# A change to a kernel

A Trainium2 kernel in raw Bass. Each change is traced through the code before it is run; then its result is given, and at the end why.

## The inputs

From the reference program:

~~~python
D_MODEL = 1024
BATCH = 1
SEQ = 1024
DEPTH = 1
DEC_BATCH = 8
DEC_SEQ = 1
PAST_LEN = 4096
PAGE_SIZE = 128
H_A = 4
DK_A = 32
DV_A = 2 * DK_A
W_A = H_A * DV_A
Q_BLOCK = 128
D_LRU = D_MODEL // 2
N_LRU_BLOCKS = 8
LRU_BLOCK = D_LRU // N_LRU_BLOCKS
CONV_W = 4
LRU_C = 8.0
H_C = 4
DH_C = 64
W_C = H_C * DH_C
DIL_PATTERNS = ((128, 1), (512, 4), (2048, 16))
MAX_WINDOW = 2048
D_MIX = W_A + D_LRU + W_C
SPLIT_SIZES = (W_A, W_A, W_A, W_A, D_LRU, D_LRU, W_C, W_C, W_C, W_C)
D_IN = sum(SPLIT_SIZES)
RMS_EPS = 1e-6
kernel_name = "hymba_diffattn_rglru_dilated_step"
_drawn_inputs = setup_inputs
def setup_inputs(seed: int = 0) -> dict:
    key = jax.random.key(seed)
    ks = jax.random.split(key, 26)
    n_pages = PAST_LEN // PAGE_SIZE
    n_used = DEC_BATCH * n_pages
    n_pool = n_used + max(1, n_used // 4)
    w_buf = min(MAX_WINDOW, PAST_LEN)
    page_table = jax.random.permutation(ks[0], n_pool)[:n_used].reshape(DEC_BATCH, n_pages).astype(jnp.int32)
    u = jax.random.uniform(ks[1], (DEPTH, D_LRU), jnp.float32, 0.9, 0.999)
    a0 = u ** (1.0 / LRU_C)
    lru_lambda = jnp.log(a0) - jnp.log1p(-a0)
    return {
        "x_prompt": _normal(ks[2], (BATCH, SEQ, D_MODEL)),
        "x_sample": _normal(ks[3], (DEC_BATCH, DEC_SEQ, D_MODEL)),
        "cache_a_k": _normal(ks[4], (DEPTH, n_pool, PAGE_SIZE, H_A, 2 * DK_A)),
        "cache_a_v": _normal(ks[5], (DEPTH, n_pool, PAGE_SIZE, H_A, DV_A)),
        "state_conv": _normal(ks[6], (DEPTH, DEC_BATCH, CONV_W - 1, D_LRU)),
        "state_lru": _normal(ks[7], (DEPTH, DEC_BATCH, D_LRU), 0.5),
        "cache_c_k": _normal(ks[8], (DEPTH, DEC_BATCH, w_buf, H_C, DH_C)),
        "cache_c_v": _normal(ks[9], (DEPTH, DEC_BATCH, w_buf, H_C, DH_C)),
        "page_table": page_table,
        "ln_pre": 1.0 + _normal(ks[10], (DEPTH, D_MODEL), 0.05),
        "ln_post": 1.0 + _normal(ks[11], (DEPTH, D_MODEL), 0.05),
        "w_in": _normal(ks[12], (DEPTH, D_MODEL, D_IN), D_MODEL ** -0.5),
        "w_out": _normal(ks[13], (DEPTH, D_MIX, D_MODEL), D_MIX ** -0.5),
        "lam_q1": _normal(ks[14], (DEPTH, DK_A), 0.1),
        "lam_k1": _normal(ks[15], (DEPTH, DK_A), 0.1),
        "lam_q2": _normal(ks[16], (DEPTH, DK_A), 0.1),
        "lam_k2": _normal(ks[17], (DEPTH, DK_A), 0.1),
        "subln_g": 1.0 + _normal(ks[18], (DEPTH, DV_A), 0.05),
        "conv_w": _normal(ks[19], (DEPTH, CONV_W, D_LRU), CONV_W ** -0.5),
        "conv_b": _normal(ks[20], (DEPTH, D_LRU), 0.01),
        "w_rgate": _normal(ks[21], (DEPTH, N_LRU_BLOCKS, LRU_BLOCK, LRU_BLOCK), LRU_BLOCK ** -0.5),
        "b_rgate": _normal(ks[22], (DEPTH, D_LRU), 0.01),
        "w_igate": _normal(ks[23], (DEPTH, N_LRU_BLOCKS, LRU_BLOCK, LRU_BLOCK), LRU_BLOCK ** -0.5),
        "b_igate": _normal(ks[24], (DEPTH, D_LRU), 0.01),
        "lru_lambda": lru_lambda,
    }
def setup_inputs(seed=0):
    import zlib
    import numpy as np
    out = dict(_drawn_inputs(seed))
    spreads = {}
    factors = {'lam_q1': 3.442,
     'lam_k1': 8.0,
     'lam_q2': 8.0,
     'lam_k2': 5.517,
     'b_rgate': 22.058,
     'b_igate': 8.0}
    for name, (base, spread) in spreads.items():
        noise = np.random.default_rng([zlib.crc32(name.encode()), seed]).standard_normal(out[name].shape)
        drawn = base * np.exp(spread * noise) if base else spread * noise
        out[name] = __import__('jax').numpy.asarray(drawn.astype(out[name].dtype))
    for name, factor in factors.items():
        out[name] = (out[name] * factor).astype(out[name].dtype)
    return out
~~~

## The kernel

This version passes the check below. Parts that the changes do not touch are left out, as marked.

~~~python
from contextlib import ExitStack
import concourse.bass as bass
from concourse import mybir
P = 128
S = 1024
NB = 8
SW = S + NB
D = 1024
KT = D // P
HA, DKA = 4, 32
HC, DHC = 4, 64
HCA = 2 * HA
# ... lines 13 to 21 left out
EPS = 1e-6
# ... lines 23 to 30 left out
TILES = [("qa0", 0), ("qa1", 128), ("ka0", 256), ("ka1", 384), ("va0", 512), ("va1", 640),
         ("vc0", 2560), ("vc1", 2688), ("qc0", 2048), ("qc1", 2176), ("kc0", 2304), ("kc1", 2432),
# ... lines 33 to 38 left out
KEPT = ["qa0", "qa1", "qc0", "qc1", "ka0", "ka1", "kc0", "kc1", "xb0", "xb1", "xb2", "xb3"]
# ... lines 40 to 42 left out
MIX = ["qa0", "qa1", "xb0", "xb1", "xb2", "xb3", "qc0", "qc1"]
# ... lines 44 to 75 left out
TURNS = [j for j in JOBS if j[1] == "turn"]
assert len(JOB_AT) == len(JOBS)
NQ = S // P
# ... lines 79 to 88 stand in the diff
assert PSTEPS + 2 * S_TAIL > max(PICK_AT) and S_MIXL < min(YS_AT)
ITEMS = []
for _u in range(-1, NU):
    if _u + 1 < NU:
        if UNITS[_u + 1][0] < HA:
            ITEMS += [("s", _u + 1, c) for c in range(2)]
        elif _u % 2:
            ITEMS += [("s", _u + 1, 0), ("s", _u + 2, 0)]
    for _i in range(4):
        if _u - 2 - _i in LRU_AT:
# ... lines 99 to 106 stand in the diff
    wide = it[0] == "norm" or (it[0] == "s" and UNITS[it[1]][1] >= 4)
    return [2 * (i % 2), 2 * (i % 2) + 1] if wide else [2 * (i % 2) + i // 2 % 2]
BEFORE = {it: sorted({max(j for j in range(ITEM_NO[it]) if b in banks_of(ITEMS[j])) for b in banks_of(it)
# ... lines 110 to 116 stand in the diff
GROUP_NO = {x: i for i, x in enumerate(GROUPS)}
def build(nc, a, o):
    with ExitStack() as ctx:
        def sem(name):
            return ctx.enter_context(nc.semaphore(name))
        top = [0]
        def at(name, shape, dt=F32):
            size = 4
            for n in shape[1:]:
                size *= n
            size = -(-size // 32) * 32
            t = nc.alloc_sbuf_tensor_at(name, shape, dt, offset=top[0])
            top[0] += size
            return t
# ... lines 131 to 139 left out
        v_a = at("v_a", [P, NQ, W_BR])
        E = [at(f"E{i}", [P, S]) for i in range(4)]
        T = [at(f"T{i}", [P, S]) for i in range(2)]
        PT = [at(f"PT{i}", [P, NQ, P]) for i in range(4)]
# ... lines 144 to 156 left out
        TMP = [at(f"TMP{i}", [P, SW]) for i in range(4)]
# ... lines 158 to 193 left out
        tile_of = {n: at(n, [P, SW]) for n in KEPT}
        xb_base = p_base + 8 * 4 * SW
        nat_base = top[0]
        nat = [at(f"nat{i}", [P, NQ, P]) for i in range(2)]
# ... lines 198 to 209 left out
        v_c = at("v_c", [P, NQ, W_BR])
        wo_raw = [tile_of[f"kc{i}"][:, 0:D] for i in range(2)]
# ... lines 212 to 238 left out
        index = at("index", [P, NB], U32)
# ... lines 240 to 243 left out
        neglam = at("neglam", [P, 1])
        rs = at("rs", [P, 2 * NQ])
        eps = at("eps", [P, 1])
# ... lines 247 to 250 left out
        gsub = at("gsub", [P, 1])
        c4 = at("c4", [P, 4])
# ... lines 253 to 259 stand in the diff
        top[0] -= 4 * 6 * DKA
        w1 = at("w1", [P, 12, 32])
# ... lines 262 to 332 left out
        acc_zero = sem("acc_zero")
        split_done = sem("split_done")
# ... lines 335 to 340 stand in the diff
        pt_out = sem("pt_out")
        attended, core_out = sem("attended"), sem("core_out")
        conv_done, lru_a, lru_om, lru_rt = sem("conv_done"), sem("lru_a"), sem("lru_om"), sem("lru_rt")
        lru_h, lru_mix = sem("lru_h"), sem("lru_mix")
        lru_sq = sem("lru_sq")
        lru_xi, lru_in, lru_last = sem("lru_xi"), sem("lru_in"), sem("lru_last")
        sq_done, nrm_done = sem("sq_done"), sem("nrm_done")
        mix_c = sem("mix_c")
        smix = sem("smix")
        tail_out = sem("tail_out")
        s_conv, ys_part = sem("s_conv"), sem("ys_part")
        sxh_done, sxl_done, ys_out = sem("sxh_done"), sem("sxl_done"), sem("ys_out")
        s_dve, s_act, s_pe = sem("s_dve"), sem("s_act"), sem("s_pe")
# ... lines 354 to 360 left out
        X_ORDER = Y_ORDER = [NQ] + list(range(NQ))
# ... lines 362 to 365 left out
        def kind(t):
            n = NAMES[t]
            return "gate" if n[0] == "g" else ("v" if n[0] == "v" else "kept")
        def gate_no(t, c):
            return 3 * sum(kind(i) == "gate" for i in range(t)) + c + 1
        def slot_of(name):
            return PASSING.index(name) % 3
        def passing_free(eng, name):
            i = PASSING.index(name)
            if i >= 3:
                before = PASSING[i - 3]
                if before[0] == "v":
                    eng.wait_ge(job, JOB_NO["turn", before, 1] + 1)
                else:
                    n = sum(slot_of(g) == slot_of(before) for g in GATES[:GATE_AT[before] + 1])
                    eng.wait_ge(gate_out[slot_of(before)], 16 * n)
        def dest(t):
            n = NAMES[t]
            return tile_of[n] if n in tile_of else passing[slot_of(n)]
        EARLY_MIX = 2
# ... lines 386 to 398 stand in the diff
            b = banks_of(it)
            return flat[:, b[0] * 512:(b[-1] + 1) * 512]
        ALL_CHUNKS = 3 * NT
        NGATE = 3 * len(GATES)
        def stage1_over(eng):
            eng.wait_ge(proj, ALL_CHUNKS)
            eng.wait_ge(evac, ALL_CHUNKS)
            eng.wait_ge(gated, NGATE)
            eng.wait_ge(job_out, len(JOBS))
        def gates_stored(eng):
            for i in range(3):
                eng.wait_ge(gate_out[i], 16 * sum(slot_of(g) == i for g in GATES))
        def a_tail(eng):
            eng.wait_ge(res_done, NB)
            eng.wait_ge(res_c_done, NB)
# ... lines 414 to 417 left out
        def _(sp):
# ... lines 419 to 422 left out
            def load_x(i):
# ... lines 424 to 426 left out
                src = x_d[s * P:(s + 1) * P, :] if s < NQ else xs_d
                n = P if s < NQ else NB
# ... lines 429 to 446 left out
            for i in range(3, NQ + 1):
# ... lines 448 to 479 left out
            for step in range(PSTEPS + 8):
# ... lines 481 to 542 left out
                if kt == 1 and t >= 1 and t - 1 < NT and kind(t - 1) == "gate":
# ... lines 544 to 557 left out
            for u in range(NU + 1):
# ... lines 559 to 566 left out
                if u - 11 in LRU_AT:
                    f = LRU_AT[u - 11]
                    sp.wait_ge(lru_in, f + 1)
                    sp.dma_start(TMP[1][:], gate_d[GATE_AT[f"gb{f}"]]).then_inc(gate_in, 16)
                    sp.wait_ge(lru_last, f + 1)
                    sp.dma_start(lr_p[0, 0, f * P:(f + 1) * P].unsqueeze(1), w1[:, 10, f:f + 1],
                                 allow_slow_non_contiguous=True).then_inc(misc_out, 16)
                if u in NORM_AT:
                    p = NORM_AT[u]
# ... lines 576 to 579 left out
                    sp.dma_start(TMP[2][:], gate_d[GATE_AT[f"ga{p}"]]).then_inc(norm_gate_in, 16)
                if u == MIX_C_AT - 4:
                    sp.wait_ge(lru_h, 4)
                    sp.dma_start(TMP[3][:], gate_d[GATE_AT["gc0"]]).then_inc(c_gate_in[0], 16)
                if u - 4 in NORM_AT and NORM_AT[u - 4] == 1:
                    sp.wait_ge(scored, ITEM_NO["ms", 1, 0] + 1)
                    sp.dma_start(TMP[0][:], gate_d[GATE_AT["gc1"]]).then_inc(c_gate_in[1], 16)
            sp.wait_ge(mix_c, 1)
            sp.dma_start(g_post[:], a["ln_post"][0].partition_broadcast(P)).then_inc(gpost_in, 16)
            for f in range(4):
                sp.dma_start(lr_s[0].rearrange("b (f p) -> f p b", p=P)[f], w1[:, 11, NB * f:NB * (f + 1)],
                             allow_slow_non_contiguous=True).then_inc(misc_out, 16)
            sp.wait_ge(ml_done, 6)
            def load_res(i):
# ... lines 594 to 596 left out
                src = x_d[s * P:(s + 1) * P, :] if s < NQ else xs_d
                sp.dma_start(x_res[i % 2][0:P if s < NQ else NB, :], src).then_inc(res_in[i % 2], 16)
            load_res(0)
            load_res(1)
            for i, s in enumerate(Y_ORDER):
                sp.wait_ge(y_add, i + 1)
                n = P if s < NQ else NB
                dst = y_p[s * P:(s + 1) * P, :] if s < NQ else y_s
                sp.dma_start(dst, y_sb[i % 2][0:n, :]).then_inc(y_out[i % 2], 16)
                if i + 2 <= NQ:
# ... lines 607 to 614 left out
        def _(pool):
            n_link = [0]
            def link(ins):
                n_link[0] += 1
                ins.then_inc(pool_link, 1)
                pool.wait_ge(pool_link, n_link[0])
# ... lines 621 to 626 left out
            def load_k(n):
# ... lines 628 to 630 left out
                pool.indirect_dma_start(kbuf[n % 3][:].rearrange("p s d -> p (s d)"), None, ck,
                                        bass.IndirectOffsetOnAxis(ap=index[:, b:b + 1], axis=0),
                                        element_offset=c * CH * W_BR).then_inc(k_in[n % 3], 16)
            def load_v(m):
# ... lines 635 to 637 left out
                pool.indirect_dma_start(vbuf[m % 3][:].rearrange("p s d -> p (s d)"), None, cv,
                                        bass.IndirectOffsetOnAxis(ap=index[:, b:b + 1], axis=0),
# ... lines 640 to 656 left out
            def split_pair(p, i):
# ... lines 658 to 666 left out
                if p >= 2 and i == 0:
                    pool.wait_ge(scored, pair_scored(p - 2))
                src = tile_of[(("qa0", "qa1", "qc0", "qc1"), ("ka0", "ka1", "kc0", "kc1"))[i // 2][p]][:, 0:S]
# ... lines 670 to 676 left out
            for step in range(PSTEPS):
# ... lines 678 to 681 left out
                if step in SPLIT_AT:
                    split_pair(0, SPLIT_AT.index(step))
            for u in range(NU):
# ... lines 685 to 688 left out
                if u - 5 in LRU_AT:
                    f = LRU_AT[u - 5]
                    pool.wait_ge(lru_a, 2 * f + 1)
                    pool.tensor_tensor(tile_of[f"xb{f}"][:, 0:S], TMP[3][:, 0:S], TMP[3][:, 0:S], ALU.mult)\
                        .then_inc(lru_sq, 1)
                if u - 9 in LRU_AT:
# ... lines 695 to 697 left out
                    pool.tensor_tensor(TMP[2][:, 0:S], TMP[2][:, 0:S], TMP[1][:, 0:S], ALU.mult).then_inc(lru_in, 1)
                if u - 12 in LRU_AT:
                    f = LRU_AT[u - 12]
                    h = tile_of[f"xb{f}"]
                    pool.wait_ge(lru_last, f + 1)
                    pool.wait_ge(gate_in, 16 * (f + 1))
                    pool.tensor_tensor(h[:, 0:S], h[:, 0:S], TMP[1][:, 0:S], ALU.mult).then_inc(lru_mix, 1)
                if u in NORM_AT:
                    p = NORM_AT[u]
                    t = tile_of[f"qa{p}"]
                    pool.wait_ge(core_out, NQ * (p + 1))
# ... lines 709 to 711 left out
                    pool.tensor_tensor(TMP[0][:, 0:S], t[:, 0:S], t[:, 0:S], ALU.mult).then_inc(sq_done, 1)
                if u in WO_AT:
                    k = WO_AT[u]
                    pool.wait_ge(woh_done, k + 1)
                    pool.tensor_tensor(wo[k][:, 1, :], wo_raw[k % 2], wo[k][:, 0, :].bitcast(F32), ALU.subtract)\
# ... lines 717 to 723 stand in the diff
        def _(act):
            n_link = [0]
            def link(ins):
                n_link[0] += 1
                ins.then_inc(act_link, 1)
                act.wait_ge(act_link, n_link[0])
# ... lines 730 to 734 left out
            def x_high(i):
                s = X_ORDER[i]
                w = P if s < NQ else NB
# ... lines 738 to 743 left out
            for i, s in enumerate(X_ORDER):
                n = P if s < NQ else NB
# ... lines 746 to 748 left out
                act.activation(xn[i % 2][0:n, :], xraw[i % 3][0:n, :], ACT.Square, accum_out=ss[0:n, i:i + 1])\
                    .then_inc(squares, 1)
                act.wait_ge(squares, i + 1)
                act.activation(rstd[0:n, i:i + 1], ss[0:n, i:i + 1], ACT.Sqrt, bias=eps[0:n, 0:1], scale=1.0 / D)\
# ... lines 753 to 760 left out
            x_high(NQ)
            def evacuate(t):
# ... lines 763 to 767 left out
                for c in range(3):
                    act.wait_ge(proj, 3 * t + c + 1)
                    src = ps[:, bank_of(t, c), 0:CW]
                    ins = act.activation(d[:, c * CW:(c + 1) * CW], src, ACT.Tanh if k == "gate" else ACT.Copy,
                                         scale=0.5 if k == "gate" else 1.0)
                    if c == 2 and k != "gate":
# ... lines 774 to 846 left out
            for step in range(PSTEPS + 8):
# ... lines 848 to 874 left out
                if step == S_ROOT:
                    act.wait_ge(s_lru, 3)
                    act.activation(w1[:, 5, :], w1[:, 5, :], ACT.Sqrt).then_inc(s_lru_act, 1)
            def exps(u):
                h, q = UNITS[u]
                w = (q + 1) * P
                for c in range(2 if h < HA else 1):
                    k = SCORE_NO["s", u, c]
# ... lines 883 to 892 stand in the diff
                    nb = min(4, q + 1 - 4 * g)
                    i = GROUP_NO[u, g]
# ... lines 895 to 900 left out
            def core_evac(n):
                p, q = divmod(n, NQ)
                act.wait_ge(attended, n + 1)
                d = tile_of[("qa0", "qa1", "qc0", "qc1")[p]]
                act.wait_ge(split_done, 4 * (p + 1))
                act.activation(d[:, q * P:(q + 1) * P], ps[:, RB, 128:256], ACT.Copy).then_inc(core_out, 1)
            def other_items(u):
                for i in range(4):
                    if u - 2 - i in LRU_AT:
                        f, w, k0 = LRU_AT[u - 2 - i], i // 2, (i % 2) * 512
                        it = ("gate", f, i)
                        act.wait_ge(scored, ITEM_NO[it] + 1)
                        if i == 0 and f >= 1:
                            act.wait_ge(lru_mix, f)
                        act.activation(TMP[1 + w][:, k0:k0 + 512], score_bank(it)[:, 0:512], ACT.Tanh,
                                       bias=hb[:, f, w:w + 1], scale=0.5).then_inc(item_read, 1)
                if u - 4 in LRU_AT:
                    f = LRU_AT[u - 4]
                    act.wait_ge(item_read, OTHER_NO["gate", f, 1] + 1)
                    act.activation(TMP[3][:, 0:S], TMP[1][:, 0:S], ACT.Exp, bias=c4[:, f:f + 1], scale=c4[:, f:f + 1])\
                       .then_inc(lru_a, 1)
                if u - 6 in LRU_AT:
                    f = LRU_AT[u - 6]
                    act.wait_ge(lru_a, 2 * f + 1)
                    act.activation(TMP[1][:, 0:S], TMP[1][:, 0:S], ACT.Tanh, bias=nc4[:, f:f + 1], scale=nc4[:, f:f + 1])\
                       .then_inc(lru_a, 1)
            def root_steps(u):
# ... lines 928 to 937 stand in the diff
                    act.activation(w1[:, 0, :].rearrange("p (b h) -> p b h", h=HC), m_c[:], ACT.Exp, scale=SCALE_C)
                    act.activation(ds_a[:], m_a[:], ACT.Exp, scale=SCALE_A).then_inc(s_act, 1)
                if u == S_RMS:
                    act.wait_ge(s_pe, 1)
                    act.activation(w1[:, 9, 0:16], ps[:, VB, 64:80], ACT.Sqrt, bias=eps[:, 0:1]).then_inc(s_act, 1)
# ... lines 943 to 946 left out
            def mix_high(k):
                n = MIX[k]
                if n[0] == "x":
                    act.wait_ge(lru_mix, k - 1)
                elif n[1] == "a":
                    act.wait_ge(nrm_done, k + 1)
                else:
                    act.wait_ge(mix_c, k - 5)
                act.activation(mh[:, k, NB:SW], tile_of[n][:, 0:S], ACT.Copy, scale=mix_scale(n)).then_inc(mh_done, 1)
            def split_wo(k):
                if k == 0:
                    gates_stored(act)
                    act.wait_ge(k_used, NK)
# ... lines 960 to 964 left out
                    act.wait_ge(attended, HA // 2 * NQ)
                if k >= 6:
                    act.wait_ge(scored, pair_scored(2))
# ... lines 968 to 970 left out
            for u in range(NU + 2):
                if u < NU:
                    exps(u)
                if 0 <= u < NU:
# ... lines 975 to 977 left out
                if 1 <= u <= NU:
                    pt_evac(u - 1)
                if u == NU:
                    act.wait_ge(scored, len(ITEMS))
                    for k in range(EARLY_MIX):
                        mix_high(k)
                if 0 <= u < NU:
# ... lines 985 to 994 left out
                if u < NU:
# ... lines 996 to 1001 left out
            for s in range(NQ + 1):
# ... lines 1003 to 1011 left out
                act.activation(y_sb[s % 2][0:n, :], src, ACT.Square, accum_out=yss[0:n, s:s + 1]).then_inc(y_sq, 1)
# ... lines 1013 to 1016 left out
        def _(dve):
            n_link = [0]
            def link(ins):
                n_link[0] += 1
                ins.then_inc(dve_link, 1)
                dve.wait_ge(dve_link, n_link[0])
# ... lines 1023 to 1074 left out
            def k_chunk(n):
# ... lines 1076 to 1085 left out
                dve.tensor_reduce(sc[b % 2][:, CH * c:CH * (c + 1), :],
                                  prod[:].rearrange("p s (h d) -> p s h d", d=DKA), AX, ALU.add).then_inc(k_used, 1)
# ... lines 1088 to 1168 left out
            def sample_lru(step):
# ... lines 1170 to 1194 left out
                if step == S_SQ:
                    dve.wait_ge(s_lru_act, 2)
                    link(dve.tensor_tensor(w1[:, 9, :], w1[:, 4, :], w1[:, 4, :], ALU.mult))
                    dve.scalar_tensor_tensor(out=w1[:, 5, :], in0=w1[:, 9, :], scalar=1.0, in1=w1[:, 5, :],
                                             op0=ALU.add, op1=ALU.mult).then_inc(s_lru, 1)
# ... lines 1200 to 1203 left out
                if step == S_H[1]:
                    link(dve.tensor_tensor(w1[:, 11, :], w1[:, 3, :], w1[:, 4, :], ALU.add))
                    link(dve.scalar_tensor_tensor(out=mix[:, 2:6, :], in0=r3(11, 4, NB), scalar=0.5,
                                                  in1=us[:, TI["gb0"]:TI["gb0"] + 4, :], op0=ALU.mult, op1=ALU.mult))
            for step in range(PSTEPS + 8):
                t, kt = divmod(step, KT)
                if kt == 0 and 1 <= t and kind(t - 1) == "gate":
# ... lines 1211 to 1217 left out
                if step == KT - 1:
                    dve.wait_ge(consts_in, 16 * NCONST)
                    link(dve.tensor_tensor(lamp[:], lamv[:, 0:2, :], lamv[:, 2:4, :], ALU.mult))
                    dve.tensor_reduce(lam2[:], lamp[:], AX, ALU.add).then_inc(s_dve, 1)
                if step == 2 * KT - 1:
                    dve.wait_ge(s_act, 1)
                    link(dve.tensor_tensor(neglam[:], lam2[:, 1:2], lam2[:, 0:1], ALU.subtract))
                    dve.tensor_scalar(neglam[:], neglam[:], LAM_INIT, None, ALU.subtract).then_inc(s_dve, 1)
# ... lines 1226 to 1229 left out
                    dve.tensor_scalar(w, e, 1.0, None, ALU.add).then_inc(s_dve, 1)
                    dve.wait_ge(s_act, 3)
                    link(dve.tensor_scalar(sp[:, 4, :], w, 1.0, None, ALU.is_equal))
                    link(dve.scalar_tensor_tensor(out=sp[:, 5, :], in0=w, scalar=-1.0, in1=sp[:, 4, :], op0=ALU.add,
                                                  op1=ALU.add))
                    link(dve.reciprocal(sp[:, 5, :], sp[:, 5, :]))
                    link(dve.tensor_tensor(sp[:, 4, :], sp[:, 3, :], sp[:, 4, :], ALU.add))
# ... lines 1237 to 1239 left out
                    link(dve.tensor_tensor(sp[:, 4, :], sp[:, 4, :], sp[:, 5, :], ALU.add))
# ... lines 1241 to 1244 left out
            def mask_scores(u):
                h, q = UNITS[u]
                w = (q + 1) * P
                scale, mask = (SCALE_A, mask_a) if h < HA else (SCALE_C, mask_c)
                if h == HA and q == 0:
                    dve.wait_ge(late_in, 16)
                for c in range(2 if h < HA else 1):
                    it = ("s", u, c)
                    k = SCORE_NO[it]
                    dve.wait_ge(scored, ITEM_NO[it] + 1)
                    if k >= 2:
                        dve.wait_ge(exped, k - 1)
                    dve.tensor_tensor_reduce(T[k % 2][:, 0:w], score_bank(it)[:, 0:w], mask[:, S - w:S], -scale, 3.0e38,
                                             ALU.add, ALU.min, negmax[:, k % 4:k % 4 + 1]).then_inc(score_read, 1)
            def probs(u):
                h, q = UNITS[u]
# ... lines 1261 to 1275 stand in the diff
                    gates_stored(dve)
                if f >= 1 and part == 0:
                    dve.wait_ge(lru_xi, f)
                    dve.wait_ge(scored, ITEM_NO["gate", f - 1, 3] + 1)
                if part == 0:
                    link(dve.tensor_scalar(y[:, 0:S], x[:, 0:S], pT[:, f, 3:4], pT[:, f, 4:5], ALU.mult, ALU.add))
                    link(dve.scalar_tensor_tensor(out=y[:, 1:S], in0=x[:, 0:S - 1], scalar=pT[:, f, 2:3],
                                                  in1=y[:, 1:S], op0=ALU.mult, op1=ALU.add))
                else:
                    link(dve.scalar_tensor_tensor(out=y[:, 2:S], in0=x[:, 0:S - 2], scalar=pT[:, f, 1:2],
                                                  in1=y[:, 2:S], op0=ALU.mult, op1=ALU.add))
                    dve.scalar_tensor_tensor(out=y[:, 3:S], in0=x[:, 0:S - 3], scalar=pT[:, f, 0:1], in1=y[:, 3:S],
                                             op0=ALU.mult, op1=ALU.add).then_inc(conv_done, 1)
            def sample_last(u):
# ... lines 1290 to 1293 left out
                if u in S_A:
                    i = S_A.index(u)
# ... lines 1296 to 1304 left out
                    if i == 2:
                        link(dve.tensor_tensor(w1[:, 2, :], w1[:, 2, :], w1[:, 3, :], ALU.add))
                        link(dve.tensor_tensor(en, en, us[:, TI["va0"]:TI["va0"] + 2, :].unsqueeze(3).to_broadcast([P, 2, NB, 2]),
                                               ALU.mult))
                    if i == 3:
                        link(dve.tensor_tensor(w1[:, 1, :], w1[:, 1, :], w1[:, 3, :], ALU.add))
                        link(dve.reciprocal(w1[:, 2, :], w1[:, 2, :]))
                    if i == 4:
                        link(dve.tensor_tensor(w1[:, 1, :], w1[:, 1, :], w1[:, 2, :], ALU.mult))
                        link(dve.scalar_tensor_tensor(out=oa, in0=num[:, :, :, 1], scalar=neglam[:, 0:1], in1=num[:, :, :, 0],
                                                      op0=ALU.mult, op1=ALU.add))
                        dve.tensor_tensor(w1[:, 8, 0:16], w1[:, 3, 0:16], w1[:, 3, 0:16], ALU.mult).then_inc(s_dve, 1)
                if u == S_GA:
                    dve.wait_ge(s_act, 5)
                    link(dve.reciprocal(w1[:, 9, 0:16], w1[:, 9, 0:16]))
# ... lines 1320 to 1323 left out
                if u in S_C:
                    i = S_C.index(u)
# ... lines 1326 to 1335 left out
                    if i == 2:
                        link(dve.tensor_tensor(dn, dn, en, ALU.add))
                        link(dve.tensor_tensor(en, en, us[:, TI["vc0"]:TI["vc0"] + 2, :], ALU.mult))
                    if i == 3:
                        link(dve.tensor_tensor(num, num, en, ALU.add))
                        link(dve.reciprocal(dn, dn))
# ... lines 1342 to 1347 left out
                    dve.wait_ge(smix, 1)
                    dve.tensor_tensor(sxl[:], mix, sxh[:].bitcast(F32), ALU.subtract).then_inc(sxl_done, 1)
# ... lines 1350 to 1356 stand in the diff
                    sample_events(PSTEPS + 2 * u + 1)
                sample_last(u)
# ... lines 1359 to 1361 left out
                if u - 6 in LRU_AT:
                    f = LRU_AT[u - 6]
                    dve.wait_ge(item_read, OTHER_NO["gate", f, 3] + 1)
                    dve.scalar_tensor_tensor(out=TMP[2][:, 0:S], in0=TMP[2][:, 0:S], scalar=1.0, in1=TMP[0][:, 0:S],
                                             op0=ALU.add, op1=ALU.mult).then_inc(lru_xi, 1)
                if u - 7 in LRU_AT:
# ... lines 1368 to 1370 left out
                    dve.scalar_tensor_tensor(out=TMP[1][:, 0:S], in0=tile_of[f"xb{f}"][:, 0:S], scalar=1.0,
                                             in1=TMP[1][:, 0:S], op0=ALU.add, op1=ALU.mult).then_inc(lru_om, 1)
                if u - 10 in LRU_AT:
                    f = LRU_AT[u - 10]
                    h = tile_of[f"xb{f}"]
                    dve.wait_ge(lru_in, f + 1)
                    dve.tensor_tensor_scan(h[:, 0:S], TMP[3][:, 0:S], TMP[2][:, 0:S], 0.0, ALU.mult, ALU.add)\
# ... lines 1378 to 1398 stand in the diff
            for k, n in enumerate(MIX):
                if k == 0:
                    dve.wait_ge(attended, NPQ)
                if k == EARLY_MIX:
                    t = tile_of["qc1"]
                    dve.wait_ge(core_out, NPQ)
                    dve.wait_ge(c_gate_in[1], 16)
                    dve.tensor_tensor(t[:, 0:S], t[:, 0:S], TMP[0][:, 0:S], ALU.mult).then_inc(mix_c, 1)
                dve.wait_ge(mh_done, k + 1)
                if k == 6:
                    dve.wait_ge(mix_c, 2)
                dve.scalar_tensor_tensor(out=ml[:, k, NB:SW], in0=tile_of[n][:, 0:S], scalar=mix_scale(n),
                                         in1=mh[:, k, NB:SW].bitcast(F32), op0=ALU.mult, op1=ALU.subtract)\
                   .then_inc(ml_done, 1)
            dve.wait_ge(gpost_in, 16)
            for s in range(NQ + 1):
# ... lines 1415 to 1417 left out
                link(dve.reciprocal(yrs[0:n, s:s + 1], yrs[0:n, s:s + 1]))
# ... lines 1419 to 1422 left out
                dve.tensor_tensor(y, y, x_res[s % 2][0:n, :], ALU.add).then_inc(y_add, 1)
        @block.tensor
        def _(pe):
# ... lines 1426 to 1435 left out
            for i, s in enumerate(X_ORDER):
                n = P if s < NQ else NB
# ... lines 1438 to 1449 left out
            def job_pe(ji):
# ... lines 1451 to 1457 left out
                elif k == "state":
                    for f in range(4):
                        ins = pe.transpose(ps[:, JB, 32 * f:32 * f + 32], srow[:, f * P:(f + 1) * P], ident[0:32, 0:32])
                elif k == "rows":
# ... lines 1462 to 1464 left out
                elif k == "tail":
                    for f in range(4):
                        ins = pe.transpose(ps[0:3, JB, f * P:(f + 1) * P], tile_of[f"xb{f}"][:, S - 3:S], ident[:])
# ... lines 1468 to 1561 left out
            for step in range(PSTEPS):
# ... lines 1563 to 1567 left out
                for c, k in [divmod(3 * kt + j, KT) for j in range(3)]:
                    if k == 0 and 3 * t + c >= 4:
                        bt, bc = divmod(3 * t + c - 4, 3)
                        if kind(bt) == "gate":
# ... lines 1572 to 1586 left out
            def scores(u):
                h, q = UNITS[u]
# ... lines 1589 to 1593 left out
                if h < HA:
# ... lines 1595 to 1597 left out
                for it, _, _ in its:
                    keep_free(pe, it)
                for k0 in range(0, w, 512):
                    ck_ = slice(k0, min(w, k0 + 512))
                    for x, y, first, last in ((qh, kh, True, False), (qh, kl, False, False), (ql, kh, False, True)):
                        for it, r0, n in its:
                            ins = pe.matmul(score_bank(it)[:, ck_], x[r0:r0 + n, cq], y[r0:r0 + n, ck_],
                                            start=first, stop=last)
                            if last and k0 + 512 >= w:
                                ins.then_inc(scored, 1)
# ... lines 1608 to 1610 left out
            def turn(u):
                h, q = UNITS[u]
# ... lines 1613 to 1615 left out
                for g in range(2 if q >= 4 else 1):
                    i = GROUP_NO[u, g]
                    if i >= 2:
# ... lines 1619 to 1625 stand in the diff
                    ins.then_inc(turned, 1)
            def attend(n):
                p, q = divmod(n, NQ)
# ... lines 1629 to 1633 left out
                if n == HA // 2 * NQ:
                    pe.wait_ge(vc_nat_in, 16)
                v = v_a if 2 * p < HA else v_c
# ... lines 1637 to 1642 left out
            for u in range(-1, NU + 2):
                if u + 1 < NU and (UNITS[u + 1][0] < HA or u % 2):
# ... lines 1645 to 1649 left out
                if 1 <= u <= NU:
                    turn(u - 1)
                for i in range(4):
                    if u - 2 - i in LRU_AT:
                        f, w, k0 = LRU_AT[u - 2 - i], i // 2, (i % 2) * 512
                        it = ("gate", f, i)
                        pe.wait_ge(conv_done, f + 1)
                        keep_free(pe, it)
                        pe.matmul(score_bank(it)[:, 0:512], bdiag[:, f, w, :], TMP[0][:, k0:k0 + 512],
                                  start=True, stop=True).then_inc(scored, 1)
                if u - 2 in NORM_AT:
                    it = ("ms", NORM_AT[u - 2], 0)
                    pe.wait_ge(sq_done, NORM_AT[u - 2] + 1)
                    keep_free(pe, it)
                    for q in range(NQ):
# ... lines 1665 to 1673 stand in the diff
                    ins.then_inc(scored, 1)
                if u == S_MS:
# ... lines 1676 to 1693 left out
                if 0 <= u < NU:
                    sample_events(PSTEPS + 2 * u)
                    sample_events(PSTEPS + 2 * u + 1)
            pe.wait_ge(core_out, NPQ)
            for s in range(NQ):
# ... lines 1699 to 1715 left out
_OUTS = [(1, S, D), (NB, 1, D), (1, 1, S, HA, 64), (1, 1, S, HA, 64), (1, NB, 1, HA, 64), (1, NB, 1, HA, 64),
         (1, 1, 3, DL), (1, NB, 3, DL), (1, 1, DL), (1, NB, DL), (1, 1, S, HC, DHC), (1, 1, S, HC, DHC),
         (1, NB, 1, HC, DHC), (1, NB, 1, HC, DHC)]
def _constants():
# ... lines 1720 to 1724 left out
    for b in range(NQ):
        dist = P * (NQ - 1 - b) + i - j
        count = sum(((dist >= 0) & (dist <= win) & (dist % dil == 0)).astype(int)
# ... lines 1728 to 1753 left out
~~~

## The check

Each version is built for the chip and then run in the instruction-level simulator with its race detector on. The run must end, and the outputs must be finite and agree with the reference within bounds. A version can fail by a data race, a semaphore race, a deadlock, NaN or inf, wrong values, a read of memory that it has not written, or a refusal by the build. The simulator fills memory that was never written with NaN and refuses most reads of bytes that still belong to an earlier tile.

## Change 1, to the kernel above

~~~diff
--- before.py
+++ after.py
@@ -79,10 +79,12 @@
 UNITS = [(2 * p + r, q) for p in range((HA + HC) // 2) for q in range(NQ) for r in range(2)]
 NU = len(UNITS)
 NPQ = NU // 2
+NUA = HA * (S // P)
 LRU_AT = {1 + 11 * f: f for f in range(4)}
 NORM_AT = {47: 0, 55: 1}
 V_C_AT = 20
-MIX_C_AT = 52
+MIX_C_AT = 59
+SPREAD_C_AT = 56
 S_TAIL, S_NEW, S_A, S_MS, S_RMS, S_GA, S_C, S_MIXH, S_MIXL = 27, 28, range(30, 35), 35, 36, 37, range(38, 43), 43, 44
 WO_AT = {41 + k: k for k in range(KT)}
 YS_AT = {51 + i + i // 4: i for i in range(8)}
@@ -99,8 +101,10 @@
             ITEMS += [("gate", LRU_AT[_u - 2 - _i], _i)]
     if _u - 2 in NORM_AT:
         ITEMS += [("ms", NORM_AT[_u - 2], 0)]
-    if _u - 5 in NORM_AT:
-        ITEMS += [("norm", NORM_AT[_u - 5], 0)]
+    if _u - 6 in NORM_AT:
+        ITEMS += [("norm", NORM_AT[_u - 6], 0)]
+    if _u - 1 == SPREAD_C_AT:
+        ITEMS += [("norm", 2, 0)]
 ITEM_NO = {it: i for i, it in enumerate(ITEMS)}
 def banks_of(it):
     i = ITEM_NO[it]
@@ -110,7 +114,8 @@
                       if any(b in banks_of(x) for x in ITEMS[:ITEM_NO[it]])}) for it in ITEMS}
 NS_BEFORE = [sum(x[0] == "s" for x in ITEMS[:i + 1]) for i in range(len(ITEMS))]
 SCORE_NO = {it: NS_BEFORE[i] - 1 for it, i in ITEM_NO.items() if it[0] == "s"}
-OTHERS = [it for it in ITEMS if it[0] in ("gate", "ms")]
+OTHERS = [it for it in ITEMS if it[0] == "gate"]
+NORMS = [it for it in ITEMS if it[0] == "norm"]
 OTHER_NO = {it: i for i, it in enumerate(OTHERS)}
 BUSY_A, BUSY_C = (4, 4, 4, 3, 2, 1, 0, 0), (2, 2, 2, 1, 0, 0, 0, 0)
 GROUPS = [(u, g) for u, (h, q) in enumerate(UNITS) for g in range(2 if q >= 4 else 1)]
@@ -253,7 +258,7 @@
         nc4 = at("nc4", [P, 4])
         sp = at("sp", [P, 6, 4])
         hb = at("hb", [P, 4, 2])
-        den = at("den", [P, 4, 2])
+        den = at("den", [P, NU, 2])
         rden = at("rden", [P, 4, 2])
         negmax = at("negmax", [P, 4])
         lamv, lamp = at("lamv", [P, 4, DKA]), at("lamp", [P, 2, DKA])
@@ -335,6 +340,7 @@
         scored = sem("scored")
         score_read = sem("score_read")
         item_read, norm_read, rs_done = sem("item_read"), sem("norm_read"), sem("rs_done")
+        ms_read, rs_rt = sem("ms_read"), sem("rs_rt")
         exped = sem("exped")
         pd_done = sem("pd_done")
         turned = sem("turned")
@@ -386,13 +392,19 @@
         def pair_scored(p):
             u = UNITS.index((2 * p + 1, NQ - 1))
             return ITEM_NO["s", u, 1 if p < 2 else 0] + 1
+        def normed(u):
+            return u < NUA or UNITS[u][0] >= HA + 2
+        def pd_no(u):
+            return sum(normed(x) for x in range(u + 1))
         def keep_free(eng, it):
             for i in BEFORE[it]:
                 b = ITEMS[i]
                 if b[0] == "s":
                     eng.wait_ge(score_read, SCORE_NO[b] + 1)
                 elif b[0] == "norm":
-                    eng.wait_ge(norm_read, b[1] + 1)
+                    eng.wait_ge(norm_read, NORMS.index(b) + 1)
+                elif b[0] == "ms":
+                    eng.wait_ge(ms_read, b[1] + 1)
                 else:
                     eng.wait_ge(item_read, OTHER_NO[b] + 1)
         def score_bank(it):
@@ -717,7 +729,7 @@
                         .then_inc(wol_done, 1)
                 if u == MIX_C_AT:
                     t = tile_of["qc0"]
-                    pool.wait_ge(core_out, 3 * NQ)
+                    pool.wait_ge(norm_read, NORMS.index(("norm", 2, 0)) + 1)
                     pool.wait_ge(c_gate_in[0], 16)
                     pool.tensor_tensor(t[:, 0:S], t[:, 0:S], TMP[3][:, 0:S], ALU.mult).then_inc(mix_c, 1)
         @block.scalar
@@ -883,10 +895,10 @@
                     e = (2 * u + c) % 4
                     act.wait_ge(score_read, k + 1)
                     if u >= 2:
-                        act.wait_ge(pd_done, u - 1)
+                        act.wait_ge(pd_done, pd_no(u - 2))
                         act.wait_ge(turned, GROUP_NO[u - 2, 1 if UNITS[u - 2][1] >= 4 else 0] + 1)
                     act.activation(E[e][:, 0:w], T[k % 2][:, 0:w], ACT.Exp, bias=negmax[:, k % 4:k % 4 + 1], scale=-1.0,
-                                   accum_out=den[:, u % 4, c:c + 1]).then_inc(exped, 1)
+                                   accum_out=den[:, u, c:c + 1]).then_inc(exped, 1)
             def pt_evac(u):
                 h, q = UNITS[u]
                 for g in range(2 if q >= 4 else 1):
@@ -928,10 +940,9 @@
                 if u - 8 in LRU_AT:
                     act.wait_ge(lru_om, LRU_AT[u - 8] + 1)
                     act.activation(TMP[1][:, 0:S], TMP[1][:, 0:S], ACT.Sqrt).then_inc(lru_rt, 1)
-                if u - 3 in NORM_AT:
-                    it = ("ms", NORM_AT[u - 3], 0)
-                    act.wait_ge(scored, ITEM_NO[it] + 1)
-                    act.activation(rs[:], score_bank(it)[:, 0:2 * NQ], ACT.Sqrt, bias=eps[:, 0:1]).then_inc(item_read, 1)
+                if u - 4 in NORM_AT:
+                    act.wait_ge(ms_read, NORM_AT[u - 4] + 1)
+                    act.activation(rs[:], rs[:], ACT.Sqrt).then_inc(rs_rt, 1)
             def sample_last(u):
                 if u == S_NEW:
                     act.wait_ge(s_dve, 5)
@@ -1261,15 +1272,20 @@
                 w = (q + 1) * P
                 n = 2 if h < HA else 1
                 e0, e1 = E[2 * u % 4], E[(2 * u + 1) % 4]
-                d, r = den[:, u % 4, 0:n], rden[:, u % 4, 0:n]
+                r = rden[:, u % 4, 0:1]
                 dve.wait_ge(exped, SCORE_NO["s", u, n - 1] + 1)
-                link(dve.reciprocal(r, d))
+                link(dve.reciprocal(r, den[:, u, n - 1:n]))
                 if h < HA:
-                    link(dve.tensor_scalar(e1[:, 0:w], e1[:, 0:w], rden[:, u % 4, 1:2], neglam[:, 0:1], ALU.mult, ALU.mult))
-                    dve.scalar_tensor_tensor(out=e0[:, 0:w], in0=e0[:, 0:w], scalar=rden[:, u % 4, 0:1], in1=e1[:, 0:w],
+                    link(dve.tensor_scalar(r, r, den[:, u, 0:1], neglam[:, 0:1], ALU.mult, ALU.mult))
+                    dve.scalar_tensor_tensor(out=e0[:, 0:w], in0=e1[:, 0:w], scalar=r, in1=e0[:, 0:w],
                                              op0=ALU.mult, op1=ALU.add).then_inc(pd_done, 1)
                 else:
-                    dve.tensor_scalar(e0[:, 0:w], e0[:, 0:w], rden[:, u % 4, 0:1], None, ALU.mult).then_inc(pd_done, 1)
+                    dve.tensor_scalar(e0[:, 0:w], e0[:, 0:w], r, None, ALU.mult).then_inc(pd_done, 1)
+            def dens(p):
+                return den[:, 2 * NQ * p:2 * NQ * (p + 1), 0]
+            def spread():
+                return dve.tensor_copy(TMP[1][:, 0:S].rearrange("p (n d) -> p n d", d=64),
+                                       rs[:].unsqueeze(2).to_broadcast([P, 2 * NQ, 64]))
             def conv(f, part):
                 x, y = tile_of[f"xb{f}"], TMP[0]
                 if f == 0 and part == 0:
@@ -1350,7 +1366,7 @@
             for u in range(NU + 1):
                 if u < NU:
                     mask_scores(u)
-                if u >= 1:
+                if u >= 1 and normed(u - 1):
                     probs(u - 1)
                 if u < NU:
                     sample_events(PSTEPS + 2 * u)
@@ -1378,21 +1394,36 @@
                        .then_inc(lru_h, 1)
                     dve.wait_ge(lru_h, f + 1)
                     dve.tensor_scalar(w1[:, 10, f:f + 1], h[:, S - 1:S], 0.5, None, ALU.mult).then_inc(lru_last, 1)
-                if u - 4 in NORM_AT:
-                    dve.wait_ge(item_read, OTHER_NO["ms", NORM_AT[u - 4], 0] + 1)
+                if u - 3 in NORM_AT:
+                    p = NORM_AT[u - 3]
+                    it = ("ms", p, 0)
+                    link(dve.tensor_tensor(rs[:], dens(p), dens(p), ALU.mult))
+                    dve.wait_ge(scored, ITEM_NO[it] + 1)
+                    dve.scalar_tensor_tensor(out=rs[:], in0=rs[:], scalar=EPS, in1=score_bank(it)[:, 0:2 * NQ],
+                                             op0=ALU.mult, op1=ALU.add).then_inc(ms_read, 1)
+                if u - 5 in NORM_AT:
+                    dve.wait_ge(rs_rt, NORM_AT[u - 5] + 1)
                     link(dve.reciprocal(rs[:], rs[:]))
-                    dve.tensor_copy(TMP[1][:, 0:S].rearrange("p (n d) -> p n d", d=64),
-                                    rs[:].unsqueeze(2).to_broadcast([P, 2 * NQ, 64])).then_inc(rs_done, 1)
-                if u - 6 in NORM_AT:
-                    p = NORM_AT[u - 6]
+                    spread().then_inc(rs_done, 1)
+                if u == SPREAD_C_AT:
+                    link(dve.reciprocal(rs[:], dens(2)))
+                    spread().then_inc(rs_done, 1)
+                if u - 2 == SPREAD_C_AT:
+                    it = ("norm", 2, 0)
+                    t = tile_of["qc0"]
+                    dve.wait_ge(scored, ITEM_NO[it] + 1)
+                    dve.wait_ge(core_out, 3 * NQ)
+                    dve.tensor_tensor(t[:, 0:S], t[:, 0:S], score_bank(it), ALU.mult).then_inc(norm_read, 1)
+                if u - 7 in NORM_AT:
+                    p = NORM_AT[u - 7]
                     it = ("norm", p, 0)
                     dve.wait_ge(scored, ITEM_NO[it] + 1)
                     dve.scalar_tensor_tensor(out=TMP[1][:, 0:S], in0=tile_of[f"qa{p}"][:, 0:S], scalar=gsub[:, 0:1],
                                              in1=score_bank(it), op0=ALU.mult, op1=ALU.mult).then_inc(norm_read, 1)
-                if u - 7 in NORM_AT:
-                    p = NORM_AT[u - 7]
+                if u - 8 in NORM_AT:
+                    p = NORM_AT[u - 8]
                     dve.wait_ge(norm_gate_in, 16 * (p + 1))
-                    dve.wait_ge(norm_read, p + 1)
+                    dve.wait_ge(norm_read, NORMS.index(("norm", p, 0)) + 1)
                     dve.scalar_tensor_tensor(out=tile_of[f"qa{p}"][:, 0:S], in0=TMP[1][:, 0:S],
                                              scalar=0.5 * (1.0 - LAM_INIT), in1=TMP[2][:, 0:S],
                                              op0=ALU.mult, op1=ALU.mult).then_inc(nrm_done, 1)
@@ -1619,7 +1650,8 @@
                         pe.wait_ge(pt_out, i - 1)
                     if g == 0:
                         keep_busy((BUSY_A if h < HA else BUSY_C)[q], 4 + i % 2)
-                        pe.wait_ge(pd_done, u + 1)
+                        pe.wait_ge(exped, SCORE_NO["s", u, 1 if h < HA else 0] + 1)
+                        pe.wait_ge(pd_done, pd_no(u))
                     for k in range(min(4, q + 1 - 4 * g)):
                         c = (4 * g + k) * P
                         ins = pe.transpose(ps[:, 4 + i % 2, k * P:(k + 1) * P], E[2 * u % 4][:, c:c + P], ident[:])
@@ -1665,9 +1697,9 @@
                         ins = pe.matmul(score_bank(it)[:, 2 * q:2 * q + 2], TMP[0][:, q * P:(q + 1) * P], bones[:, 0:P:64],
                                         start=True, stop=True)
                     ins.then_inc(scored, 1)
-                if u - 5 in NORM_AT:
-                    it = ("norm", NORM_AT[u - 5], 0)
-                    pe.wait_ge(rs_done, NORM_AT[u - 5] + 1)
+                if u - 6 in NORM_AT or u - 1 == SPREAD_C_AT:
+                    it = ("norm", NORM_AT[u - 6] if u - 6 in NORM_AT else 2, 0)
+                    pe.wait_ge(rs_done, NORMS.index(it) + 1)
                     keep_free(pe, it)
                     for q in range(NQ):
                         ins = pe.transpose(score_bank(it)[:, q * P:(q + 1) * P], TMP[1][:, q * P:(q + 1) * P], ident[:])
~~~

### Trace

1. Hunks in order.
- Constants: `NUA` = 32, `MIX_C_AT` 52 to 59, `SPREAD_C_AT = 56`.
- ITEMS: "norm" moves from `_u - 5` to `_u - 6`; `("norm", 2, 0)` is added at `_u - 1 == SPREAD_C_AT`, that is `_u` = 57.
- `OTHERS` holds gates only; `NORMS` is new.
- `den` grows from [P,4,2] to [P,NU,2].
- New semaphores `ms_read` and `rs_rt`.
- `normed`, `pd_no`, and `keep_free` with "norm" and "ms" branches.
- Pool's qc0 product waits `norm_read` instead of `core_out`.
- `exps`: wait `pd_no(u - 2)`, accumulator into `den[:, u, c]`.
- `root_steps`: Sqrt of `rs` in place, after `ms_read`.
- `probs`: rescaled algebra; new `dens` and `spread`.
- DVE loop: probs only where `normed`; new steps at u-3, u-5, SPREAD, SPREAD+2, u-7, u-8.
- PE: `turn` waits `exped` and `pd_no`; norm transposes at u-6 or u = 57.

2. Units and counts. `UNITS` gives u = 16p + 2q + r, so NU = 64. Units 0 to 31 are A, 32 to 47 are heads 4 and 5, 48 to 63 are heads 6 and 7. `normed` is false only for 32 to 47. `pd_no(31)` = 32, `pd_no(40)` = 32, `pd_no(48)` = 33, `pd_no(63)` = 48. DVE increments `pd_done` once per normed unit, so the counts agree with `if u >= 1 and normed(u - 1)`.

3. Does E get overwritten early for an unnormed unit? At u = 34, `exps` waits `pd_done` 32 and `turned` for unit 32. The only reader of unit 32's E is `turn`, which itself waits `exped` through SCORE_NO. The line `act.wait_ge(turned, GROUP_NO[u - 2, ...] + 1)` covers the reuse. At u = 49 the same two waits name unit 47, again read only by `turn`.

4. Algebra. For A, r = neglam·den0/den1 and e0 becomes e0 + r·e1, which is den0 times the old value. The mean square then carries den0², and `rs` = den0²·EPS + ms is rooted and inverted, so qa·(1/rs) equals the old normalised value. `dens(p)` runs over 2q + r, the column order of `score_bank(it)[:, 2 * q:2 * q + 2]`. For C, `den[:, u, 0:1]` is the only slot read and the only one written. Values agree.

5. Operands. `tensor_scalar(r, r, den[...], neglam[...])` has two fp32 [P,1] scalars, which the Trainium skill allows because they share a dtype. The `ms` step has one PSUM input, `score_bank`, beside SBUF `rs`. The growth of `den` is 64·8 - 32 = 480 bytes per partition; the total cannot be formed from the printed lines.

6. Is `den` ordered before `dens(2)` at DVE u = 56? Unit 56 has SCORE_NO 64 + 24 = 88, and `mask_scores(56)` waits `exped` 87, which covers scores 0 to 86, unit 47 (score 79) among them. That wait closes it.

7. `NORMS` order. norm 0 comes at `_u` = 53, norm 2 at 57, norm 1 at 61, so indices are 0, 1, 2. `rs_done` increments come at DVE u = 52, 56, 60 and `norm_read` at 54, 58, 62: the same order. The counts agree.

8. Reuse of `rs` and `TMP[1]`. DVE u = 50 forms `rs`, ACT roots it after `ms_read`, and DVE u = 52 waits `rs_rt` before the reciprocal. `TMP[1]` is read by PE for norm 0; DVE waits `scored` at u = 54 before overwriting it, and last reads it at u = 55, with the `link` wait on the reciprocal between that read and the u = 56 write. Nothing wrong appears there.

9. Now the bank waits, with item numbers. Before `_u` = 49 there are 64 A scores, 18 C scores (units 32 to 49) and 16 gates, 98 in all. From there:
- `_u` = 49: s50 = 98, s51 = 99, ms0 = 100
- `_u` = 51: s52 = 101, s53 = 102
- `_u` = 53: s54 = 103, s55 = 104, norm0 = 105
- `_u` = 55: s56 = 106, s57 = 107
- `_u` = 57: s58 = 108, s59 = 109, ms1 = 110, norm2 = 111
- `_u` = 59: s60 = 112, s61 = 113
- `_u` = 61: s62 = 114, s63 = 115, norm1 = 116

10. norm0 (105, wide, banks 2 and 3). Prior users are s52 in bank 2 (101) and s54 in bank 3 (103). PE at u = 53 waits for `mask_scores(54)`. DVE performs that at the top of u = 54, before its norm0 wait (`u - 7`) in the same trip. It proceeds. norm1 (116, banks 0 and 1) waits for s62, read at the top of DVE u = 62, before the norm1 wait there. It proceeds as well.

11. norm2 (111). Odd and wide, so banks 2 and 3. s59 has q = (59 - 48)//2 = 5, which is at least 4, so it is wide; its number 109 is odd, so it also takes banks 2 and 3. ms1 (110) is even and sits in bank 1. `BEFORE` takes the largest earlier user of each bank, hence s59 for both. `keep_free` therefore gives PE `eng.wait_ge(score_read, SCORE_NO[b] + 1)` with b = s59: SCORE_NO 64 + 27 = 91, so `score_read` 92.

12. Who raises `score_read` to 92? Only `mask_scores(59)`, issued by DVE at the top of trip u = 59. Does DVE reach it? At u = 58, after `mask_scores(58)`, the block `if u - 2 == SPREAD_C_AT` is entered (58 - 2 = 56) and executes `dve.wait_ge(scored, ITEM_NO[it] + 1)` with it = norm2, i.e. `scored` 112. PE raises `scored` in item order, and the 112th increment comes from the norm2 transposes, which lie behind the wait for `score_read` 92. So DVE waits for norm2 and norm2 waits for a later DVE instruction.

13. Could the absolute count be wrong? It does not matter: s59 and norm2 lie two items apart, with ms1 between them (`_u - 2` = 55 is in NORM_AT), so their parity is equal and both are wide. Could PE take norm2 later, or DVE issue `mask_scores(59)` sooner? PE's norm2 branch belongs to u = 57, and DVE's `mask_scores(u)` runs only for its own u. Each queue keeps its order, so neither side moves.

14. Does anything stop earlier? ms1 waits for s58 in bank 1, read by `mask_scores(58)` at the top of DVE u = 58; DVE's `u - 3` step in that trip then gets `scored` 111 and passes. `rs_done` 2 was raised at u = 56. Execution arrives exactly at the cycle.

15. Weighing. Algebra, counters and buffer reuse hold on the printed lines. The PE–DVE cycle at PE u = 57 and DVE u = 58 is certain on every schedule: DVE holds at `scored` 112 while PE holds at `score_read` 92. The qc0 product on Pool and everything after would never run. The forecast is a deadlock.

Verdict before the run: it deadlocks (chance of passing: 3 in 100).

### Result

The version deadlocked.

~~~text
DeadlockException: Deadlock detected!
simulate(): machine quiescent with 33 timeline(s) still parked — deadlock:
  core 0 I-1195: parked on SemWait { wait: SyncWait { sync_type: semaphore, id: 194, ant_name: Some("norm_read"), wait_mode: sem_ge_imm, wait_value: Some(2), wait_reg: None }, receive_overhead_ns: 8 }
  core 0 I-2584: parked on SemWait { wait: SyncWait { sync_type: semaphore, id: 200, ant_name: Some("turned"), wait_mode: sem_ge_imm, wait_value: Some(83), wait_reg: None }, receive_overhead_ns: 4 }
  core 0 I-4273: parked on SemWait { wait: SyncWait { sync_type: semaphore, id: 191, ant_name: Some("scored"), wait_mode: sem_ge_imm, wait_value: Some(112), wait_reg: None }, receive_overhead_ns: 11 }
  core 0 I-481: parked on SemWait { wait: SyncWait { sync_type: semaphore, id: 216, ant_name: Some("mix_c"), wait_mode: sem_ge_imm, wait_value: Some(1), wait_reg: None }, receive_overhead_ns: 0 }
  core 0 I-8706: parked on SemWait { wait: SyncWait { sync_type: semaphore, id: 192, ant_name: Some("score_read"), wait_mode: sem_ge_imm, wait_value: Some(92), wait_reg: None }, receive_overhead_ns: 29 }
[cut]
~~~

## Trying a fix

Step 12 of the trace found this cycle: the message's `score_read` 92 and `scored` 112 are its two waits. The line `if u - 2 == SPREAD_C_AT:` sets it off; the step must follow `mask_scores(59)`. The waits on `norm_read` 2 and `turned` 83 are consequences.

~~~diff
--- before.py
+++ after.py
@@ -1409,5 +1409,5 @@
                     link(dve.reciprocal(rs[:], dens(2)))
                     spread().then_inc(rs_done, 1)
-                if u - 2 == SPREAD_C_AT:
+                if u - 3 == SPREAD_C_AT:
                     it = ("norm", 2, 0)
                     t = tile_of["qc0"]
~~~

At u = 59 the Vector queue raises `score_read` to 92 before it waits for `scored` 112, so the transposes can run. `norm_read` 2 then comes before `mask_scores(60)`, which frees banks 2 and 3 for unit 61, and `TMP[1]` is rewritten only at u = 60. Pool's product takes the same count. Left-out waits around u = 59, the memory total and value faults hidden by the stop remain as risks, all looking modest. Chance of passing: 86 in 100.

The patched version failed with a semaphore race.

~~~text
SemaphoreRace: DVE (I-4330) increments semaphore 216:mix_c from 1 to 2 and is not ordered after SP (I-481)'s wait for it >= 1, which can be met by Pool (I-1196) (incremented it to 1) and also by this update: on hardware the wait may pass after either.
~~~

### A second try, on top of the first

The first fault is gone: the run reaches `mix_c`, past the cycle, and shows a race that the deadlock hid. SP waits in `sp.wait_ge(mix_c, 1)`, meant for Pool's qc0 product; Vector's qc1 product also increments `mix_c`. With `MIX_C_AT` 52, Pool's product stood before its square at u = 55, whose `sq_done` reached Vector through the tensor queue's `ms` matmuls. `MIX_C_AT = 59` puts it after the last square. Vector's waits `attended`, `core_out` and `c_gate_in[1]` name nothing of that product, so its increment could come first. A repair must order it after Pool's. Vector waiting for `mix_c` 1 does that, and covers the scalar queue's `act.wait_ge(mix_c, k - 5)` at k = 6 too. Moving Pool back would precede norm 2, which Pool must follow.

~~~diff
--- before.py
+++ after.py
@@ -1435,4 +1435,5 @@
                     dve.wait_ge(core_out, NPQ)
                     dve.wait_ge(c_gate_in[1], 16)
+                    dve.wait_ge(mix_c, 1)
                     dve.tensor_tensor(t[:, 0:S], t[:, 0:S], TMP[0][:, 0:S], ALU.mult).then_inc(mix_c, 1)
                 dve.wait_ge(mh_done, k + 1)
~~~

Only Pool can now bring `mix_c` to 1, and Vector's increment follows it, which settles both waits for 1. Pool's product needs `norm_read` 2, raised at Vector u = 59, and `c_gate_in[0]`, so no cycle appears on the printed lines. `norm_read`, `ms_read`, `rs_done` and `rs_rt` each have one incrementing engine. A data race on a buffer loaded by a left-out line, or wrong values, could still show. Chance of passing: 85 in 100.

The patched version passed the check.

The run confirms both edits together. The first alone failed with the race; the second alone was not run, and it would leave the bank cycle in place. The patched version was not run on a chip. The patch cures both faults and keeps the change. It gives up the overlap of the qc0 and qc1 products and puts Vector's norm 2 step one trip later. The second try's "Moving Pool back would precede norm 2" names the wrong harm: with its wait for `norm_read` 2 kept, the product could not run before norm 2. Moved back to u = 52, it would hold back Pool's u = 55 square, which ms1 and so norm 2 need, a deadlock. Its "A repair must order it after Pool's" is too strict: a semaphore of its own for the qc1 product, with the waits for 2 split over both semaphores, would also remove the race.

## Why change 1 failed

The rule, from the code: an in-order queue must not wait for an item whose banks it frees later in that same queue. Before change 1 there was no norm2, so no such item stood behind s59.

The second fault has its own rule: when two engines increment one semaphore and some wait asks for a lower count, an increment that this wait does not count, but by which it can also be met, must be ordered after the wait, or after the increments which the wait counts. Before the change Pool's earlier product gave that order.

A chip would be exposed to the deadlock too (not run): the Trainium skill's PSUM page makes VectorE's queue strict FIFO and keeps matmuls in program order.

The trace in hindsight. Steps 9, 11 and 12 decided the deadlock, and step 14 also holds, since execution arrived at exactly those waits.

Step 15 is false in "Algebra, counters and buffer reuse hold on the printed lines". The counters did not hold: `mix_c` is incremented by two engines, and the change moved Pool's increment past the square whose chain, through ms1 and the gc1 load, led to DVE's. The run of the first try showed this as a semaphore race at SP's wait for 1. ACT's `act.wait_ge(mix_c, k - 5)` at k = 6 was open in the same way. The patched version keeps `MIX_C_AT = 59` and supplies the order with a wait on DVE.

To carry over. When an item is added to a rotating bank order, find the item that last held its banks and check that the engine freeing them does so before, in its own queue, it waits for the new item. When a step moves to a later trip, recheck which chains ordered its increments against another engine's on the same semaphore.
